# A change to a kernel

A Trainium2 kernel in Tile for eight cores. Each change is traced through the code before it is run; then its result is given, and at the end why.

## The inputs

From the reference program:

~~~python
D_MODEL = 1024
BATCH = 1
SEQ = 1024
DEPTH = 1
BRANCH_WIDTH = D_MODEL // 2
HEAD_DIM = 64
N_BRANCH = 4
CONV_WIDTH_A = BRANCH_WIDTH
CONV_K = 3
NSA_HEADS = BRANCH_WIDTH // HEAD_DIM
NSA_KV_GROUPS = 2
NSA_REP = NSA_HEADS // NSA_KV_GROUPS
NSA_WIDTH = NSA_HEADS * HEAD_DIM
KV_WIDTH = NSA_KV_GROUPS * HEAD_DIM
CMP_BLOCK = 32
CMP_STRIDE = 16
SLC_BLOCK = 64
SLC_TOPN = 16
WIN = 512
Q_BLOCK = 128
NEG = -1e30
FORCE = 1e6
POOL_WINDOWS = (2, 4, 8, 16)
POOL_GROUPS = len(POOL_WINDOWS)
POOL_GROUP_DIM = BRANCH_WIDTH // POOL_GROUPS
POOL_WIDTH = BRANCH_WIDTH
SGU_CHUNK = 128
SGU_GROUPS = 4
SGU_WIDTH = BRANCH_WIDTH
SGU_GROUP_DIM = SGU_WIDTH // SGU_GROUPS
D_FF = 2816
FF_CONV_K = 3
RMS_EPS = 1e-6
IN_SPLITS = (CONV_WIDTH_A, CONV_WIDTH_A, CONV_WIDTH_A, NSA_WIDTH, 6 * KV_WIDTH, 3 * NSA_HEADS,
             POOL_WIDTH, 2 * SGU_WIDTH, N_BRANCH * D_MODEL)
N_IN = sum(IN_SPLITS)
kernel_name = 'hybrid_gated_parallel_mixer'
_drawn_inputs = setup_float32
def setup_float32(seed: int = 0) -> dict:
    key = jax.random.key(0)
    k = jax.random.split(key, 20)
    f32 = jnp.float32
    nrm = lambda kk, shape: jax.random.normal(kk, shape, f32)
    L = DEPTH
    return {
        'x': nrm(k[0], (BATCH, SEQ, D_MODEL)),
        'norm1_g': 1.0 + 0.1 * nrm(k[1], (L, D_MODEL)),
        'w_in': nrm(k[2], (L, D_MODEL, N_IN)) * D_MODEL ** -0.5,
        'conv_a_w': nrm(k[3], (L, CONV_K, CONV_WIDTH_A)) * CONV_K ** -0.5,
        'qk_norm_g': 1.0 + 0.1 * nrm(k[4], (L, 4, HEAD_DIM)),
        'cmp_pe': 0.5 * nrm(k[5], (L, 2, CMP_BLOCK, HEAD_DIM)),
        'cmp_w1': nrm(k[6], (L, 2, CMP_BLOCK * HEAD_DIM, HEAD_DIM)) * (CMP_BLOCK * HEAD_DIM) ** -0.5,
        'cmp_w2': nrm(k[7], (L, 2, HEAD_DIM, HEAD_DIM)) * HEAD_DIM ** -0.5,
        'pool_w': nrm(k[8], (L, POOL_GROUPS, POOL_GROUP_DIM, POOL_GROUP_DIM)) * POOL_GROUP_DIM ** -0.5,
        'pool_scale': 1.0 + 0.1 * nrm(k[9], (L, POOL_WIDTH)),
        'sgu_norm_g': 1.0 + 0.1 * nrm(k[10], (L, SGU_WIDTH)),
        'sgu_w': nrm(k[11], (L, SGU_GROUPS, SGU_CHUNK, SGU_CHUNK)) * SGU_CHUNK ** -0.5,
        'sgu_b': 1.0 + 0.1 * nrm(k[12], (L, SGU_GROUPS, SGU_CHUNK)),
        'w_branch': nrm(k[13], (L, N_BRANCH, BRANCH_WIDTH, D_MODEL)) * BRANCH_WIDTH ** -0.5,
        'w_o': nrm(k[14], (L, D_MODEL, D_MODEL)) * D_MODEL ** -0.5,
        'norm2_g': 1.0 + 0.1 * nrm(k[15], (L, D_MODEL)),
        'w_up': nrm(k[16], (L, D_MODEL, 2 * D_FF)) * D_MODEL ** -0.5,
        'conv_ff_w': nrm(k[17], (L, FF_CONV_K, D_FF)) * FF_CONV_K ** -0.5,
        'w_down': nrm(k[18], (L, D_FF, D_MODEL)) * D_FF ** -0.5,
    }
def setup_float32(seed=0):
    import zlib
    import numpy as np
    out = dict(_drawn_inputs(seed))
    spreads = {}
    factors = {'qk_norm_g': 8.0, 'sgu_norm_g': 2.76}
    for name, (base, spread) in spreads.items():
        noise = np.random.default_rng([zlib.crc32(name.encode()), seed]).standard_normal(out[name].shape)
        drawn = base * np.exp(spread * noise) if base else spread * noise
        out[name] = __import__('jax').numpy.asarray(drawn.astype(out[name].dtype))
    for name, factor in factors.items():
        out[name] = (out[name] * factor).astype(out[name].dtype)
    return out
def setup_inputs():
    return {k: jnp.asarray(v).astype(jnp.bfloat16) for k, v in setup_float32(0).items()}
~~~

## The kernel

This version passes the check below. Parts that the changes do not touch are left out, as marked.

~~~python
import ml_dtypes
import numpy as np
from contextlib import ExitStack
from concourse import bass, mybir
from concourse.libnrt import PhysicalAddress, get_dma_mask_from_physical, logical_to_physical_core_id
F32 = mybir.dt.float32
BF = mybir.dt.bfloat16
ACT = mybir.ActivationFunctionType
OP = mybir.AluOpType
AX = mybir.AxisListType
GROUPS = [list(range(8))]
NEG = -1e30
def input_shard_spec():
    c = ("core_a", "core_b", "hbm")
    return {"conv_ff_w": (None, None, c), "conv_a_w": (None, None, c)}
def _consts():
    p = np.arange(128)[:, None]
    f = np.arange(128)[None, :]
    ident = (p == f).astype(np.float32)
    mu = np.where(f > p, NEG, 0.0)
    mut = np.where(p > f, NEG, 0.0)
    me = np.where(f <= p, NEG, 0.0)
# ... lines 23 to 41 left out
def kernel(tc, ins, outs):
    nc = tc.nc
    out = outs[0]
    V, S, PE, PL = nc.vector, nc.scalar, nc.tensor, nc.gpsimd
# ... lines 46 to 60 left out
    def dma(o, i, eng=None, chain=0, after=None):
        ins_ = (eng or nc.sync).dma_start(out=o, in_=i)
        if after is not None:
            tc.add_manual_dep(ins_.ins, after.ins.name, dep, reason="behind the exchange")
        if chain:
            if len(wq) >= chain:
                tc.add_manual_dep(ins_.ins, wq[-chain].ins.name, dep, reason="throttle")
            wq.append(ins_)
        return ins_
    CH = 3
    with ExitStack() as es:
        cst = es.enter_context(tc.sbuf_pool(name="cst", bufs=1))
        wp = es.enter_context(tc.sbuf_pool(name="wp", bufs=14))
        p1 = ExitStack()
        wk = p1.enter_context(tc.sbuf_pool(name="wk", bufs=1))
        wk2 = p1.enter_context(tc.sbuf_pool(name="wk2", bufs=2))
        ps1 = ExitStack()
        pp = ps1.enter_context(tc.psum_pool(name="pp", bufs=1))
        def mmt(nm="mm"):
            return pp.tile([128, 512], F32, name=nm, tag="mm", bufs=6)
        def tpt(nm="tp"):
            return pp.tile([128, 1024], BF, name=nm, tag="tp", bufs=1)
        xt = cst.tile([128, 1024], BF, name="xt")
        ident = cst.tile([128, 128], BF, name="ident")
        prg = cst.tile([8, 128], BF, name="prg")
        g1t = cst.tile([128, 8], F32, name="g1t")
# ... lines 87 to 89 left out
        prow = cst.tile([64, 128], BF, name="prow")
        V.memset(prow[:], 0.0)
        prf = cst.tile([128, 64], F32, name="prf")
        mhalf = cst.tile([128, 8], F32, name="mhalf")
        scr = cst.tile([128, 8], F32, name="scr")
        def mark():
            with tc.issue_after(cc1.last_trigger.ins):
                gn[0] += 1
                return PL.memset(scr[:, gn[0]:gn[0] + 1], 0.0)
        PL.memset(mhalf[:], -0.5)
        def whalf(nm):
            return wp.tile([128, 2048], BF, name=nm, tag="W")
        def wcols(nm, c0, n, ch=CH, after=None):
            r = []
            for u in range(2):
                v_ = whalf("%s_%d" % (nm, u))[:, 0:4 * n].rearrange("p (k n) -> p k n", k=4)
                dma(v_, w_in[512 * u:512 * u + 512, bass.ds(c0, n) if not isinstance(c0, int) else slice(c0, c0 + n)].rearrange("(k p) n -> p k n", p=128), chain=ch, after=after)
                r += [v_[:, k, :] for k in range(4)]
            return r
        w_kva = wcols("w_kva", 2048, 512, 0)
        w_kvb = wcols("w_kvb", 2560, 280, 0)
        wac = cst.tile([128, 8, 5, 64], BF, name="wac")
        def load_wac(i, **kw):
            c0 = (512, 1024, 0, 2840)[i]
            dma(wac[:, :, i, :], w_in[:, bass.ds(pid * 64 + c0, 64)].rearrange("(k p) n -> p k n", p=128), **kw)
        load_wac(0)
        load_wac(1)
        cmain = cst.tile([128, 5 * 128 + 512 + 1024], BF, name="cmain")
        MU, MUT, ME, MET, TRIL = [cmain[:, i * 128:(i + 1) * 128] for i in range(5)]
        MC = cmain[:, 640:1152].rearrange("p (i n) -> p i n", i=8)
        MCT = cmain[:, 1152:2176]
        aux = cst.tile([128, 28], F32, name="aux")
        anyv = aux[:, 0:8]
        R1 = cst.tile([128, 8, 262], BF, name="R1")
        R2 = cst.tile([128, 8, 384], BF, name="R2")
        H = cst.tile([128, 8, 8, 128], BF, name="H")
        TG = cst.tile([128, 8, 4, 128], BF, name="TG")
        ACr = cst.tile([128, 8, 128], BF, name="ACr")
        OB = cst.tile([128, 8, 64], BF, name="OB")
        KC = cst.tile([128, 128], BF, name="KC")
        RX = R1[0:2, :, 0:128]
        ARs = [R2[:, :, 128 * a:128 * a + 128] for a in range(3)]
        cc1 = es.enter_context(tc.collective(
            replica_groups=GROUPS, shared_outs=[R1[:], R2[:], H[:], TG[:], ACr[:], OB[:]], sems=16))
        V.memset(R2[64:128, :, :], 0.0)
        V.memset(KC[:], 0.0)
        def xchg(cc, i, dst, src, acq, **kw):
            inc = cc.remote_dma_broadcast_einops(dst, src, remote_sem=cc.sems[i], **kw)
            cc.wait_inc(cc.sems[i], inc, acquire=acq)
        A2A = dict(rearrange="R p S f -> S p R f")
        AG = dict(repeat="R p f -> S p R f")
        w1bd = wk.tile([128, 32, 128], BF, name="w1bd", tag="Pm0")
        V.memset(w1bd[0:64, :, 64:128], 0.0)
        PL.memset(w1bd[64:128, :, 0:64], 0.0)
        pe_n = cst.tile([32, 2, 64], BF, name="pe_n")
        w2t = cst.tile([128, 128], BF, name="w2t")
        V.memset(w2t[:], 0.0)
        order = [0, 2, 3, 1]
        tp = tpt()
        PE.transpose(tp[:, 0:8], prg[:], ident[0:8, 0:8])
        V.tensor_copy(g1t[:], tp[:, 0:8])
        g1 = g1t[:].unsqueeze(2)
        st = cst.tile([128, 2], F32, name="st")
        rst = cst.tile([128, 1], F32, name="rst")
        junk = wk.tile([128, 1024], BF, name="junk", tag="t2")
        S.activation(junk[:], xt[:], ACT.Square, accum_out=st[:, 0:1])
        V.tensor_scalar(out=st[:, 1:2], in0=st[:, 0:1], scalar1=1.0 / 1024, scalar2=1e-6, op0=OP.mult, op1=OP.add)
        r0pow = PL.tensor_tensor(out=rst[:], in0=st[:, 1:2], in1=mhalf[:, 0:1], op=OP.pow)
        hn = wk.tile([128, 1024], BF, name="hn", tag="t1")
        V.tensor_scalar(out=hn[:], in0=xt[:], scalar1=rst[:], scalar2=None, op0=OP.mult)
        hT = cst.tile([128, 8, 128], BF, name="hT")
        tph = pp.tile([128, 1024], BF, name="tph", tag="o", bufs=1)
        for k in range(8):
            PE.transpose(tph[:, k * 128:(k + 1) * 128], hn[:, k * 128:(k + 1) * 128], ident[:])
        for u in range(2):
            V.tensor_tensor(out=hT[:, 4 * u:4 * u + 4], in0=tph[:, 512 * u:512 * u + 512].rearrange("p (k s) -> p k s", k=4),
                            in1=g1[:, 4 * u:4 * u + 4].to_broadcast([128, 4, 128]), op=OP.mult)
        xchg(cc1, 2, H[:].rearrange("p r k s -> p r (k s)"), hT[:].rearrange("p k s -> p (k s)"), [H[:]], **AG)
        hsent = mark()
        hM = [hT[:, k, :] for k in range(8)]
        w_q = wcols("w_q", 1536, 512, 0, after=hsent)
        load_wac(2, after=hsent)
        load_wac(3, after=hsent)
        with tc.issue_after(r0pow.ins):
            for r0, src in ((8, ins["norm2_g"][0].rearrange("(k p) -> k p", p=128)),
                            (16, ins["sgu_norm_g"][0].rearrange("(k p) -> k p", p=128)),
# ... lines 176 to 178 left out
            for u in range(2):
                dma(prow[36:39, 64 * u:64 * u + 64], ins["conv_a_w"][0], eng=nc.gpsimd)
        kva, kvb = mmt("kva"), mmt("kvb")
        for k in range(8):
            PE.matmul(kva[:], hM[k], w_kva[k], start=k == 0, stop=k == 7)
        cvn = wk.tile([128, 2, 2, 64], BF, name="cvn")
# ... lines 185 to 187 left out
        B1 = wk.tile([128, 8, 262], BF, name="B1", tag="B1")
        B2 = wk.tile([64, 8, 384], BF, name="B2", tag="B2")
        with tc.issue_after(r0pow.ins):
            PL.memset(B1[:, :, 192:193], 1.0)
            PL.memset(B1[:, :, 257:258], 1.0)
            PL.memset(B1[:, :, 261:262], 0.0)
        tpc = pp.tile([128, 1024], BF, name="tpc", tag="o", bufs=1)
# ... lines 195 to 198 left out
        for g in range(2):
            S.copy(B1[:, 4 * g:4 * g + 4, 128:192], kva[:, 384 + 64 * g:448 + 64 * g].unsqueeze(1).to_broadcast([128, 4, 64]))
        ge = wk.tile([128, 24], F32, name="ge")
        S.activation(ge[:], kvb[:, 256:280], ACT.Exp, scale=-1.0)
        V.tensor_scalar(out=ge[:], in0=ge[:], scalar1=1.0, scalar2=None, op0=OP.add)
        V.reciprocal(ge[:], ge[:])
        V.tensor_copy(B1[:, :, 258:261], ge[:].rearrange("p (h c) -> p h c", h=8))
        V.tensor_copy(B1[:, 0:4, 193:257], kvb[:, 128:192].unsqueeze(1).to_broadcast([128, 4, 64]))
        S.copy(B1[:, 4:8, 193:257], kvb[:, 192:256].unsqueeze(1).to_broadcast([128, 4, 64]))
        xchg(cc1, 0, R1[:], B1[:], [R1[:]], **A2A)
        a2a1 = mark()
        wm = wcols("wm", pid * 512 + 4376, 512, after=a2a1)
# ... lines 211 to 217 left out
        sq = wk.tile([128, 12, 64], F32, name="sq")
        rq = cst.tile([128, 12], F32, name="rq")
        S.activation(sq[:, 8:10, :], kva[:, 256:384].rearrange("p (g d) -> p g d", g=2), ACT.Square)
        S.activation(sq[:, 10:12, :], kvb[:, 0:128].rearrange("p (g d) -> p g d", g=2), ACT.Square)
        def rsq(a, b):
            V.tensor_reduce(out=rq[:, a:b], in_=sq[:, a:b, :], axis=AX.X, op=OP.add)
            V.tensor_scalar(out=rq[:, a:b], in0=rq[:, a:b], scalar1=1.0 / 64, scalar2=1e-6, op0=OP.mult, op1=OP.add)
            PL.tensor_tensor(out=rq[:, a:b], in0=rq[:, a:b], in1=mhalf[:, 0:b - a], op=OP.pow)
        qn = wk.tile([128, 8, 64], BF, name="qn")
        kn = wk.tile([128, 4, 64], BF, name="kn")
        rsq(8, 12)
        V.tensor_tensor(out=kn[:, 0:2, :], in0=kva[:, 256:384].rearrange("p (g d) -> p g d", g=2),
                        in1=rq[:, 8:10].unsqueeze(2).to_broadcast([128, 2, 64]), op=OP.mult)
        V.tensor_tensor(out=kn[:, 2:4, :], in0=kvb[:, 0:128].rearrange("p (g d) -> p g d", g=2),
                        in1=rq[:, 10:12].unsqueeze(2).to_broadcast([128, 2, 64]), op=OP.mult)
        def q_part():
            qps = mmt("qps")
            with tc.issue_after(ac_last[0].ins):
                for k in range(8):
                    q_last = PE.matmul(qps[:], hM[k], w_q[k], start=k == 0, stop=k == 7)
            tp = tpt("tppr")
            with tc.issue_after(q_last.ins):
                PE.transpose(tp[:, 0:64], prow[:], ident[0:64, 0:64])
            V.tensor_copy(prf[:], tp[:, 0:64])
            V.tensor_scalar(out=prf[0:64, 32:33], in0=prf[0:64, 32:33], scalar1=0.125, scalar2=None, op0=OP.mult)
            S.activation(sq[:, 0:8, :], qps[:].rearrange("p (h d) -> p h d", h=8), ACT.Square)
            rsq(0, 8)
            V.tensor_tensor(out=qn[:], in0=qps[:].rearrange("p (h d) -> p h d", h=8),
                            in1=rq[:, 0:8].unsqueeze(2).to_broadcast([128, 8, 64]), op=OP.mult)
            yield
            tpk = tpt("tpk")
            with tc.issue_after(q_last.ins):
                for i in range(4):
                    PE.transpose(tpk[0:64, i * 128:(i + 1) * 128], kn[:, i, :], ident[:])
            for i in range(4):
                ty, g = i // 2, i % 2
                o_, i_ = B2[:, 4 * g:4 * g + 4, 128 + 128 * ty:256 + 128 * ty], tpk[0:64, i * 128:(i + 1) * 128].unsqueeze(1).to_broadcast([64, 4, 128])
                V.tensor_scalar(out=o_, in0=i_, scalar1=prf[0:64, 34 + ty:35 + ty], scalar2=None, op0=OP.mult)
            yield
            yield
            tpq = pp.tile([128, 1024], BF, name="tpq", tag="o", bufs=1)
            for h in range(8):
                PE.transpose(tpq[0:64, h * 128:(h + 1) * 128], qn[:, h, :], ident[:])
            S.activation(B2[:, :, 0:128], tpq[0:64, :].rearrange("p (h s) -> p h s", h=8), ACT.Copy, scale=prf[0:64, 32:33])
            xchg(cc1, 1, R2[0:64], B2[:], [R2[0:64]], **A2A)
            yield
        ACs = wk.tile([128, 8, 128], BF, name="ACs")
        ub = wk.tile([128, 514], F32, name="ub")
        pl = wk.tile([128, 528], F32, name="pl")
        ab = wk.tile([128, 512], F32, name="ab")
        lo, hi = slice(0, 64), slice(64, 128)
        ac_last = [None]
        def br_ac():
            V.memset(ub[0:64, 0:2], 0.0)
            V.memset(pl[64:128, 0:16], 0.0)
            for hb in range(2):
                p_ca = mmt("pca")
                me_, ot = (lo, hi) if hb == 0 else (hi, lo)
                for k in range(8):
                    ac_last[0] = PE.matmul(p_ca[:], wac[:, k, 0:2, :], H[:, 4 * hb:4 * hb + 4, k, :], start=k == 0, stop=k == 7)
                    if k % 4 == 3:
                        yield
                ac = wk.tile([128, 512], F32, name="ac")
# ... lines 281 to 285 left out
            for hb in range(2):
                p_bp = mmt("pbp")
                me_, ot = (lo, hi) if hb == 0 else (hi, lo)
                for k in range(8):
# ... lines 290 to 294 left out
                if hb == 0:
                    S.copy(pl[lo, 0:16], pl[hi, 512:528])
        def mix(a_, b_, na=1, nb=1):
            for n_, _ in enumerate(a_):
                if n_ % na == na - 1:
                    for _i in range(nb):
                        next(b_, None)
        ac_ = br_ac()
        next(ac_)
        next(ac_)
        q_ = q_part()
        mix(ac_, q_)
        for _ in q_:
            pass
# ... lines 309 to 313 left out
        poolw = cst.tile([128, 8, 128], BF, name="poolw")
        swn = cst.tile([128, 4, 128], BF, name="swn")
        bB = cst.tile([128, 4, 128], BF, name="bB")
        wsv = wcols("wsv", 3864, 512, after=a2a2)
        wsu = wcols("wsu", 3352, 512, after=a2a2)
        dma(swn[:], ins["sgu_w"][0].rearrange("g t s -> t g s"), after=a2a2)
        dma(bB[:].rearrange("p g t -> p (g t)"), ins["sgu_b"][0].rearrange("g t -> (g t)").unsqueeze(0).to_broadcast([128, 512]), after=a2a2)
        dma(poolw[64:128], ins["pool_w"][0].rearrange("g (u c) d -> c (g u) d", u=2), after=a2a2)
        hid = wk.tile([128, 64], BF, name="hid")
        def cmp_head():
            S.copy(w1bd[0:64, :, 0:64], w1c[0:64])
            V.tensor_copy(w1bd[64:128, :, 64:128], w1c[64:128])
            peT = cst.tile([128, 32], BF, name="peT")
            tpp = tpt("tpp")
            with tc.issue_after(ac_last[0].ins):
                PE.transpose(tpp[:, 0:32], pe_n[:].rearrange("l j d -> l (j d)"), ident[0:32, 0:32])
            V.tensor_copy(peT[:], tpp[:, 0:32])
            yield
            pb = mmt("pb")
            for l in range(32):
                PE.matmul(pb[:, 0:1], w1bd[:, l, :], peT[:, l:l + 1], start=l == 0, stop=l == 31)
            peb = cst.tile([128, 1], F32, name="peb")
            V.tensor_copy(peb[:], pb[:, 0:1])
            yield
            CT = wk.tile([128, 1024], BF, name="CT", tag="B1")
            V.tensor_copy(CT[:].rearrange("p (r s) -> p r s", r=8), R1[:, :, 0:128])
            hc = mmt("hc")
            for l in range(32):
                PE.matmul(hc[:, 0:63], w1bd[:, l, :], CT[:, l:l + 16 * 62 + 1:16], start=l == 0, stop=l == 31)
            ct = wk.tile([128, 64], F32, name="ct")
            ce = wk.tile([128, 64], F32, name="ce")
            V.tensor_scalar(out=ct[:, 0:63], in0=hc[:, 0:63], scalar1=peb[:], scalar2=None, op0=OP.add)
            S.activation(ce[:, 0:63], ct[:, 0:63], ACT.Exp, scale=-1.0)
            V.tensor_scalar(out=ce[:, 0:63], in0=ce[:, 0:63], scalar1=1.0, scalar2=None, op0=OP.add)
            V.reciprocal(ce[:, 0:63], ce[:, 0:63])
            V.tensor_mul(hid[:, 0:63], ct[:, 0:63], ce[:, 0:63])
            yield
        VC = wk.tile([128, 65], BF, name="VC")
        kcs = wk.tile([64, 64], F32, name="kcs")
        rk = cst.tile([64, 2], F32, name="rk")
        kcn = wk.tile([64, 64], BF, name="kcn")
        with tc.issue_after(r0pow.ins):
            PL.memset(VC[:], 0.0)
            PL.memset(VC[:, 64:65], 1.0)
        def cmp_tail():
            kvc = mmt("kvc")
            PE.matmul(kvc[0:63, 0:128], hid[:, 0:63], w2t[:], start=True, stop=True)
            V.tensor_copy(VC[0:63, 0:64], kvc[0:63, 64:128])
            S.activation(kcs[0:63, :], kvc[0:63, 0:64], ACT.Square, accum_out=rk[0:63, 0:1])
            V.tensor_scalar(out=rk[0:63, 1:2], in0=rk[0:63, 0:1], scalar1=1.0 / 64, scalar2=1e-6, op0=OP.mult, op1=OP.add)
            PL.tensor_tensor(out=rk[0:63, 0:1], in0=rk[0:63, 1:2], in1=mhalf[0:63, 0:1], op=OP.pow)
            V.tensor_scalar(out=kcn[0:63, :], in0=kvc[0:63, 0:64], scalar1=rk[0:63, 0:1], scalar2=None, op0=OP.mult)
            yield
            yield
            tpkc = tpt("tpkc")
            PE.transpose(tpkc[0:64, 0:63], kcn[0:63, :], ident[0:63, 0:63])
            V.tensor_scalar(out=KC[0:64, 0:63], in0=tpkc[0:64, 0:63], scalar1=prf[0:64, 33:34], scalar2=None, op0=OP.mult)
            yield
        OS = wk.tile([128, 8, 64], BF, name="OS")
        def qT(i):
            return R2[:, i, 0:128]
        def smax_chunk(i, typ, j0, j1, dst):
            ps = mmt("smx")
            n = (j1 - j0) * 128
            masks = []
            if j1 - 1 == i:
                masks.append((MU, (i - j0) * 128))
            if typ == 1 and j0 == i - 4:
                masks.append((ME, 0))
            PE.matmul(ps[:, 0:n], qT(i), R2[:, j0:j1, 128 + 128 * typ:256 + 128 * typ],
                      start=True, stop=not masks)
            for a, (m, o) in enumerate(masks):
                PE.matmul(ps[:, o:o + 128], ident[:], m, start=False, stop=a == len(masks) - 1)
            V.tensor_reduce(out=dst, in_=ps[:, 0:n], axis=AX.X, op=OP.max)
        pms = [None, None]
        NMXs = [None, None]
        def att_max(hb):
            pms[hb] = pm = wk2.tile([128, 4, 3, 2], F32, name="pm")
            NMXs[hb] = NMX = wk2.tile([128, 4, 67], BF, name="NMX")
            with tc.issue_after(r0pow.ins):
                PL.memset(NMX[:, :, 0:64], 0.0)
            for qi in range(4):
                i = 4 * hb + qi
                for typ in range(2):
                    lo = 0 if typ == 0 else max(0, i - 4)
                    if hb == 0:
                        smax_chunk(i, typ, lo, i + 1, pm[:, qi, typ, 0:1])
                    else:
                        mid = 4 if typ == 0 else lo + 3
                        smax_chunk(i, typ, lo, mid, pm[:, qi, typ, 0:1])
                        smax_chunk(i, typ, mid, i + 1, pm[:, qi, typ, 1:2])
                    yield
        def att_neg(hb):
            pm, NMX = pms[hb], NMXs[hb]
            nch = 1 + hb
            psc = mmt("psc")
            for qi in range(4):
                i = 4 * hb + qi
                PE.matmul(psc[:, qi * 64:(qi + 1) * 64], qT(i), KC[:, 0:64], start=True, stop=False)
                PE.matmul(psc[:, qi * 64:(qi + 1) * 64], ident[:], MC[:, i, :], start=False, stop=True)
            V.tensor_reduce(out=NMX[:, :, 66:67], in_=psc[:, 0:256].rearrange("p (q n) -> p q n", q=4),
                            axis=AX.X, op=OP.max, negate=True)
            V.tensor_reduce(out=NMX[:, :, 64:66], in_=pm[:, :, 0:2, 0:nch], axis=AX.X, op=OP.max, negate=True)
            yield
            pn = mmt("pn")
            for qi in range(4):
                PE.matmul(pn[0:67, qi * 128:(qi + 1) * 128], NMX[:, qi, :], ident[:], start=True, stop=True)
            V.tensor_copy(R2[64:67, 4 * hb:4 * hb + 4, 0:128], pn[64:67, :].rearrange("p (q s) -> p q s", q=4))
            yield
        Pms = [None, None]
        Pcs = [None, None]
        def att_exp(hb):
            Pms[hb] = Pm = wk.tile([128, 2, 4 * hb + 4, 512], BF, name="Pm%d" % hb, tag="Pm%d" % hb)
            Pcs[hb] = Pc = wk2.tile([128, 512], BF, name="Pc")
            for j in range(4 * hb + 4):
                for typ in range(2):
                    i0 = max(j, 4 * hb)
                    i1 = 4 * hb + 4 if typ == 0 else min(4 * hb + 4, j + 5)
                    if i1 <= i0:
                        continue
                    a, b = (i0 - 4 * hb) * 128, (i1 - 4 * hb) * 128
                    ps = mmt("sT")
                    masks = []
                    if i0 == j:
                        masks.append((MUT, a))
                    if typ == 1 and i1 == j + 5:
                        masks.append((MET, b - 128))
                    PE.matmul(ps[:, a:b], R2[:, j, 128 + 128 * typ:256 + 128 * typ], R2[:, i0:i1, 0:128],
                              start=True, stop=not masks)
                    for c, (m, o) in enumerate(masks):
                        PE.matmul(ps[:, o:o + 128], ident[:], m, start=False, stop=c == len(masks) - 1)
                    S.activation(Pm[:, typ, j, a:b], ps[:, a:b], ACT.Exp)
                    yield
            ps = mmt("sTc")
            PE.matmul(ps[:], KC[:], R2[:, 4 * hb:4 * hb + 4, 0:128], start=True, stop=False)
            PE.matmul(ps[:], ident[:], MCT[:, 512 * hb:512 * hb + 512], start=False, stop=True)
            S.activation(Pc[:], ps[:], ACT.Exp)
            yield
        def att_pv(hb):
            Pm, Pc = Pms[hb], Pcs[hb]
            for qp in range(2):
                po = pp.tile([128, 2, 3, 65], F32, name="po", tag="o", bufs=1)
                i0 = 4 * hb + 2 * qp
                for u in range(2):
                    i = i0 + u
                    qs = slice((2 * qp + u) * 128, (2 * qp + u + 1) * 128)
                    for typ in range(2):
                        lo = 0 if typ == 0 else max(0, i - 4)
                        for j in range(lo, i + 1):
                            PE.matmul(po[:, u, 1 + typ, :], Pm[:, typ, j, qs], R1[:, j, 128 + 65 * typ:193 + 65 * typ],
                                      start=j == lo, stop=j == i)
                    PE.matmul(po[:, u, 0, :], Pc[:, qs], VC[:], start=True, stop=True)
                    yield
                cf = wk2.tile([128, 2, 3], F32, name="cf")
                V.reciprocal(cf[:], po[:, :, :, 64])
                V.tensor_mul(cf[:], cf[:], R1[:, i0:i0 + 2, 258:261])
                V.tensor_mul(cf[:, :, 0:1], cf[:, :, 0:1], anyv[:, i0:i0 + 2].unsqueeze(2))
                ow = wk2.tile([128, 2, 3, 64], F32, name="ow")
                V.tensor_tensor(out=ow[:].rearrange("p u b d -> p (u b) d"),
                                in0=po[:].rearrange("p u b d -> p (u b) d")[:, :, 0:64],
                                in1=cf[:].rearrange("p u b -> p (u b)").unsqueeze(2).to_broadcast([128, 6, 64]), op=OP.mult)
                oo = wk2.tile([128, 2, 64], F32, name="oo")
                PL.tensor_add(oo[:], ow[:, :, 0, :], ow[:, :, 1, :])
                PL.tensor_add(OS[:, i0:i0 + 2, :], oo[:], ow[:, :, 2, :])
                yield
        brT = [None] * 4
        def br_d():
            tpw = tpt("tpw")
            for g in range(4):
                PE.transpose(tpw[:, g * 128:(g + 1) * 128], swn[:, g, :], ident[:])
            WT = cst.tile([128, 4, 128], BF, name="WT")
            V.tensor_tensor(out=WT[:], in0=tpw[:, 0:512].rearrange("p (g t) -> p g t", g=4),
                            in1=TRIL.unsqueeze(1).to_broadcast([128, 4, 128]), op=OP.mult)
            psv, psu = mmt("psv"), mmt("psu")
            for k in range(8):
                PE.matmul(psv[:], hM[k], wsv[k], start=k == 0, stop=k == 7)
                if k % 4 == 3:
                    yield
            for c in range(4):
                for k in range(8):
                    PE.matmul(psu[:, c * 128:(c + 1) * 128], wsu[k][:, c * 128:(c + 1) * 128], hM[k], start=k == 0, stop=k == 7)
                yield
            vg = wk.tile([128, 512], F32, name="vg")
            S.activation(vg[:], psv[:], ACT.Gelu)
            uT = wk.tile([128, 4, 128], BF, name="uT")
            S.activation(uT[:].rearrange("p c s -> p (c s)"), psu[:], ACT.Gelu)
            ms = cst.tile([128, 4], F32, name="ms")
            vsq = wk.tile([128, 512], BF, name="vsq")
            S.activation(vsq[:], vg[:], ACT.Square, accum_out=ms[:, 0:1])
            V.tensor_scalar(out=ms[:, 1:2], in0=ms[:, 0:1], scalar1=1.0 / 512, scalar2=1e-6, op0=OP.mult, op1=OP.add)
            PL.tensor_tensor(out=ms[:, 2:3], in0=ms[:, 1:2], in1=mhalf[:, 0:1], op=OP.pow)
            vb = wk.tile([128, 512], BF, name="vb")
            V.tensor_scalar(out=vb[:], in0=vg[:], scalar1=ms[:, 2:3], scalar2=None, op0=OP.mult)
            yield
            yield
            ps = mmt("pmix")
            for g in range(4):
                PE.matmul(ps[:, g * 128:(g + 1) * 128], vb[:, g * 128:(g + 1) * 128], WT[:, g, :], start=True, stop=True)
            mx = wk.tile([128, 4, 128], F32, name="mx")
            for g in range(4):
                V.scalar_tensor_tensor(out=mx[:, g, :], in0=ps[:, g * 128:(g + 1) * 128], scalar=prf[:, 16 + g:17 + g],
                                       in1=bB[:, g, :], op0=OP.mult, op1=OP.add)
            odT = cst.tile([128, 4, 128], BF, name="odT")
            V.tensor_mul(odT[:], mx[:], uT[:])
            brT[3] = odT
            yield
        def br_ac_vec():
            t1 = wk.tile([128, 528], F32, name="t1", tag="t1")
            t2 = wk.tile([128, 528], F32, name="t2", tag="t2")
            PL.tensor_add(t1[:, 1:528], pl[:, 1:528], pl[:, 0:527])
            y = wk.tile([128, 512], F32, name="ya")
            S.activation(y[:], ub[:, 0:512], ACT.Copy, scale=prf[:, 36:37])
            V.scalar_tensor_tensor(out=y[:], in0=ub[:, 1:513], scalar=prf[:, 37:38], in1=y[:], op0=OP.mult, op1=OP.add)
            V.scalar_tensor_tensor(out=y[:], in0=ub[:, 2:514], scalar=prf[:, 38:39], in1=y[:], op0=OP.mult, op1=OP.add)
            yield
            for u, r_ in ((0, lo), (1, hi)):
                V.tensor_tensor(out=ACs[0:64, 4 * u:4 * u + 4, :].rearrange("p r s -> p (r s)"), in0=ab[r_], in1=y[r_], op=OP.mult)
            for a_, b_, s_, c_ in ((t2, t1, 2, 8), (t1, t2, 4, 9), (t2, t1, 8, 10)):
                n0 = 2 * s_ - 1
                V.scalar_tensor_tensor(out=a_[:, n0:528], in0=b_[:, n0 - s_:528 - s_], scalar=aux[:, c_:c_ + 1],
                                       in1=b_[:, n0:528], op0=OP.mult, op1=OP.add)
            yield
            sc_ = wk.tile([128, 16], F32, name="sc_")
            V.tensor_tensor(out=sc_[hi], in0=t2[hi, 16:32], in1=aux[hi, 12:28], op=OP.mult)
            for u, r_ in ((0, hi), (1, lo)):
                V.scalar_tensor_tensor(out=ACs[hi, 4 * u:4 * u + 4, :].rearrange("p r s -> p (r s)"), in0=t2[r_, 16:528],
                                       scalar=aux[r_, 11:12], in1=pl[r_, 16:528], op0=OP.mult, op1=OP.subtract)
            V.tensor_tensor(out=ACs[hi, 0, 0:16], in0=sc_[hi], in1=pl[hi, 16:32], op=OP.subtract)
            xchg(cc1, 3, ACr[:], ACs[:], [ACr[:]], **A2A)
            yield
        def gates(i):
            TS = wk.tile([128, 8, 2, 128], BF, name="TS%d" % i, tag="B%d" % (i + 1))
            for b in range(2):
                for hb in range(2):
                    ps = mmt("pg")
                    for k in range(8):
                        PE.matmul(ps[:], wm[k][:, (2 * i + b) * 128:(2 * i + b + 1) * 128], H[:, 4 * hb:4 * hb + 4, k, :], start=k == 0, stop=k == 7)
                        if k % 4 == 3:
                            yield
                    S.activation(TS[:, 4 * hb:4 * hb + 4, b, :], ps[:].rearrange("p (r s) -> p r s", r=4), ACT.Tanh, scale=0.5)
            xchg(cc1, 4 + i, TG[:, :, 2 * i:2 * i + 2, :].rearrange("p r b s -> p r (b s)"), TS[:].rearrange("p r b s -> p r (b s)"), [TG[:]], **A2A)
            yield
        def post_ac():
            oaT = cst.tile([128, 4, 128], BF, name="oaT")
            for u in range(2):
                V.tensor_copy(oaT[64 * u:64 * u + 64], ACr[0:64, u:8:2, :])
            brT[0] = oaT
            ps = mmt("pc")
            for r in range(8):
                PE.matmul(ps[:, (r // 2) * 128:(r // 2 + 1) * 128], poolw[64:128, r, :], ACr[64:128, r, :],
                          start=r % 2 == 0, stop=r % 2 == 1)
            ocT = cst.tile([128, 4, 128], BF, name="ocT")
            V.tensor_tensor(out=ocT[:], in0=ps[:].rearrange("p (g s) -> p g s", g=4),
                            in1=prf[:, 20:24].unsqueeze(2).to_broadcast([128, 4, 128]), op=OP.mult)
            brT[2] = ocT
            yield
        M = cst.tile([128, 8, 128], F32, name="M")
        Mb = cst.tile([128, 8, 128], BF, name="Mb")
        tms = cst.tile([128, 2, 4, 128], F32, name="tms")
        wbs = {}
        def load_wb(br):
            r = []
            for u in range(2):
                v_ = whalf("wb%d%d" % (br, u))[:].rearrange("p (k n) -> p k n", k=2)
                dma(v_, ins["w_branch"][0, br, 256 * u:256 * u + 256, :].rearrange("(k p) n -> p k n", p=128), chain=CH)
                r += [v_[:, 0, :], v_[:, 1, :]]
            wbs[br] = r
        def merge(n_):
            br = order[n_]
            wb = wbs[br]
            for dh in range(2):
                pb_ = mmt("pbr")
                for dt_ in range(4):
                    for k in range(4):
                        c0 = (4 * dh + dt_) * 128
                        PE.matmul(pb_[:, dt_ * 128:(dt_ + 1) * 128], wb[k][:, c0:c0 + 128], brT[br][:, k, :], start=k == 0, stop=k == 3)
                yield
                g_ = TG[:, 2 * br + dh, :, :]
                p4 = pb_[:].rearrange("p (d s) -> p d s", d=4)
                ms_ = M[:, 4 * dh:4 * dh + 4, :]
                if n_ == 0:
                    V.scalar_tensor_tensor(out=ms_, in0=g_, scalar=1.0, in1=p4, op0=OP.add, op1=OP.mult)
                else:
                    tm = tms[:, dh]
                    V.scalar_tensor_tensor(out=tm, in0=g_, scalar=1.0, in1=p4, op0=OP.add, op1=OP.mult)
                    dst = Mb[:, 4 * dh:4 * dh + 4, :] if n_ == 3 else ms_
                    (V if n_ == 3 else PL).tensor_add(dst, ms_, tm)
        for br in order:
            load_wb(br)
        wo = []
        for hf in range(2):
            r = []
            for u in range(2):
                v_ = whalf("wo%d%d" % (hf, u))[:].rearrange("p (k n) -> p k n", k=4)
                dma(v_, ins["w_o"][0, 512 * u:512 * u + 512, 512 * hf:512 * hf + 512].rearrange("(k p) n -> p k n", p=128), chain=CH)
                r += [v_[:, k, :] for k in range(4)]
            wo.append(r)
        def chain_(*gs):
            for g in gs:
                yield from g
        def run(main, fill, every):
            n = 0
            for _ in main:
                n += 1
                if n % every == 0:
                    next(fill, None)
        for _ in br_ac_vec():
            pass
        cmp_ = chain_(cmp_head(), cmp_tail())
        fill = chain_(gates(0), gates(1), br_d(), post_ac(), merge(0), merge(1), merge(2))
        for _ in range(2):
            next(fill)
        mix(chain_(att_max(0), cmp_, att_max(1), att_neg(0), att_neg(1)), fill)
        mix(chain_(att_exp(0), att_pv(0), att_exp(1), att_pv(1)), fill, 2)
        xchg(cc1, 6, OB[:], OS[:], [OB[:]], **A2A)
        for _ in fill:
            pass
        obT = cst.tile([128, 4, 128], BF, name="obT")
        tpo = tpt("tpo")
        for c in range(4):
            PE.transpose(tpo[:, c * 128:(c + 1) * 128], OB[:, 2 * c:2 * c + 2, :].rearrange("p h d -> p (h d)"), ident[:])
        V.tensor_copy(obT[:].rearrange("p c s -> p (c s)"), tpo[:, 0:512])
        brT[1] = obT
        p1.close()
        wf = es.enter_context(tc.sbuf_pool(name="wf", bufs=1, reuse_waits="tile"))
        wu = wf.tile([128, 8, 2, 352], BF, name="wu")
        for i in range(2):
            dma(wu[:, :, i, :], w_up[:, bass.ds(pid * 352 + 2816 * i, 352)].rearrange("(k p) n -> p k n", p=128), chain=CH)
        Hf = H[:].rearrange("p r k s -> p (r k s)")
        H2 = [Hf[:, 4096 * i:4096 * i + 4096].rearrange("p (r k s) -> p r k s", r=8, k=4) for i in range(2)]
        FO = [Hf[:, 4096 * i:4096 * i + 4096].rearrange("p (r f) -> p r f", r=8) for i in range(2)]
        for _ in merge(3):
            pass
        x2 = wf.tile([128, 1024], F32, name="x2")
        x2b = wf.tile([128, 1024], BF, name="x2b")
        jk2 = wf.tile([128, 1024], BF, name="jk2")
        s2 = cst.tile([128, 8], F32, name="s2")
        x2T = wf.tile([128, 8, 128], BF, name="x2T")
        ones2 = cst.tile([2, 128], BF, name="ones2")
        V.memset(ones2[:], 1.0)
        for hf in range(2):
            cs = slice(hf * 512, (hf + 1) * 512)
            ps = mmt("pwo")
            for k in range(8):
                PE.matmul(ps[:], Mb[:, k, :], wo[hf][k], start=k == 0, stop=k == 7)
            V.scalar_tensor_tensor(out=x2b[:, cs], in0=ps[:], scalar=0.5, in1=xt[:, cs], op0=OP.mult, op1=OP.add)
            tp2 = tpt("tp2")
            for k in range(4):
                PE.transpose(tp2[:, k * 128:(k + 1) * 128], x2b[:, hf * 512 + k * 128:hf * 512 + (k + 1) * 128], ident[:])
            V.tensor_tensor(out=x2T[:, 4 * hf:4 * hf + 4, :], in0=tp2[:, 0:512].rearrange("p (k s) -> p k s", k=4),
                            in1=prf[:, 8 + 4 * hf:12 + 4 * hf].unsqueeze(2).to_broadcast([128, 4, 128]), op=OP.mult)
            V.scalar_tensor_tensor(out=x2[:, cs], in0=ps[:], scalar=0.5, in1=xt[:, cs], op0=OP.mult, op1=OP.add)
            S.activation(jk2[:, cs], x2[:, cs], ACT.Square, accum_out=s2[:, hf:hf + 1])
            xchg(cc1, 7 + hf, H2[hf].rearrange("p r k s -> p r (k s)"),
                 x2T[:, 4 * hf:4 * hf + 4, :].rearrange("p k s -> p (k s)"), [H2[hf]], **AG)
        h2_sent = mark()
        V.tensor_add(s2[:, 2:3], s2[:, 0:1], s2[:, 1:2])
        V.tensor_scalar(out=s2[:, 3:4], in0=s2[:, 2:3], scalar1=1.0 / 1024, scalar2=1e-6, op0=OP.mult, op1=OP.add)
        PL.tensor_tensor(out=s2[:, 4:5], in0=s2[:, 3:4], in1=mhalf[:, 0:1], op=OP.pow)
        rhl = cst.tile([128, 2], BF, name="rhl")
        V.tensor_copy(rhl[:, 0:1], s2[:, 4:5])
        V.tensor_sub(rhl[:, 1:2], s2[:, 4:5], rhl[:, 0:1])
        pr = mmt("pr")
        PE.matmul(pr[0:2, 0:128], rhl[:], ident[:], start=True, stop=True)
        rr = cst.tile([2, 128], BF, name="rr")
        V.tensor_copy(rr[:], pr[0:2, 0:128])
        xchg(cc1, 9, RX, rr[:], [RX], **AG)
        ps1.close()
        ps2 = es.enter_context(tc.psum_pool(name="ps2", bufs=1, reuse_waits="tile"))
        MT = ((0, 128), (128, 128), (256, 96))
        cfw = cst.tile([128, 3, 3], BF, name="cfw")
        cff = cst.tile([128, 3, 3], F32, name="cff")
# ... lines 686 to 698 left out
        dn = [ps2.tile([128, 512], F32, name="dn%d" % i) for i in range(3)]
        RB = wf.tile([128, 1024], F32, name="RB")
        def fmm(nm):
            return ps2.tile([128, 512], F32, name=nm, tag="fmm", bufs=5)
        banks = {}
        def up_mm(a, hb, kh):
            m0, mn = MT[a]
            if kh == 0:
                banks[a, hb] = (fmm("fg"), fmm("fu"))
            for u in range(2):
                for k in range(4):
                    PE.matmul(banks[a, hb][u][0:mn, :], wu[:, 4 * kh + k, u, m0:m0 + mn], H2[kh][:, 4 * hb:4 * hb + 4, k, :],
                              start=kh == 0 and k == 0, stop=kh == 1 and k == 3)
        gss, ATs = {}, {}
        def up_tail(a, hb):
            m0, mn = MT[a]
            pg, pu = banks[a, hb]
            if hb == 0:
                gss[a] = wf.tile([128, 1026], F32, name="gs", bufs=2)
                ATs[a] = wf.tile([128, 8, 128], BF, name="AT", bufs=2)
# ... lines 719 to 722 left out
            y = wf.tile([128, 512], F32, name="fy", bufs=2)
# ... lines 724 to 726 left out
            sy = wf.tile([128, 512], F32, name="fsy", bufs=2)
# ... lines 728 to 750 left out
        def to_rank0(i, c0, n, src):
            fo = FO[c0 // 512][:, :, c0 % 512:c0 % 512 + n]
            for arm in tc.SwitchCoreId([mybir.EngineType.Pool, mybir.EngineType.SP], n=128):
                r = arm.logical % 8
                root = PhysicalAddress.from_phys(logical_to_physical_core_id(arm.logical - r))
                def mask(c):
                    return get_dma_mask_from_physical(logical_to_physical_core_id(arm.logical - r + c), root.phys)
# ... lines 758 to 760 left out
                else:
                    cc1.wait_inc(cc1.sems[i], sum(bin(mask(c)).count("1") for c in range(1, 8)), acquire=[fo])
                    dma(o3[:, 0, c0:c0 + n], src)
                    dma(o3[:, 1:8, c0:c0 + n], fo[:, 1:8, :])
        pieces = ((0, 512), (512, 256), (768, 256))
        last = [None]
        def down(i, a):
# ... lines 768 to 775 left out
            if a == 2:
                fin = wf.tile([128, n], BF, name="fin%d" % i)
# ... lines 778 to 782 left out
~~~

## The check

Each version is built for the chip and then run in the instruction-level simulator with its race detector on. The run must end, and the outputs must be finite and agree with the reference within bounds. A version can fail by a data race, a semaphore race, a deadlock, NaN or inf, wrong values, a read of memory that it has not written, or a refusal by the build. The simulator fills memory that was never written with NaN and refuses most reads of bytes that still belong to an earlier tile. Tile gives a tile its slot at its first write; tiles of one tag take their slots in the order in which the code first writes them, while other ready work may be reordered; a deadlock over slots is found when the kernel is built. The race detector takes semaphore waits and drains, with what follows from them, as order. Queue order serves between TensorE's matmuls and transposes, except in the row-tile case below; on another engine it does not order a compute instruction's write after an earlier compute instruction's read, whatever the distance. It also counts as data races, when nothing orders them, two engines on one PSUM bank and 32-partition quadrant, reads included; two matmuls from different row tiles of one tiling mode into one bank and quadrant; and two Pool instructions in which different Q7 cores both read or both write the same 16 partitions, the cores being counted from each operand's start partition. A wait on an engine's compute instruction covers its earlier compute instructions. Most reads of SBUF or PSUM bytes last written under another tensor's name are refused, padding included.

## Change 1, to the kernel above

~~~diff
--- before.py
+++ after.py
@@ -145,6 +145,8 @@
         w2t = cst.tile([128, 128], BF, name="w2t")
         V.memset(w2t[:], 0.0)
         order = [0, 2, 3, 1]
+        ident2 = cst.tile([128, 128], BF, name="ident2")
+        V.tensor_scalar(out=ident2[:], in0=ident[:], scalar1=2.0, scalar2=None, op0=OP.mult)
         tp = tpt()
         PE.transpose(tp[:, 0:8], prg[:], ident[0:8, 0:8])
         V.tensor_copy(g1t[:], tp[:, 0:8])
@@ -240,6 +242,7 @@
                 PE.transpose(tp[:, 0:64], prow[:], ident[0:64, 0:64])
             V.tensor_copy(prf[:], tp[:, 0:64])
             V.tensor_scalar(out=prf[0:64, 32:33], in0=prf[0:64, 32:33], scalar1=0.125, scalar2=None, op0=OP.mult)
+            V.tensor_scalar(out=prf[:, 8:16], in0=prf[:, 8:16], scalar1=0.5, scalar2=None, op0=OP.mult)
             S.activation(sq[:, 0:8, :], qps[:].rearrange("p (h d) -> p h d", h=8), ACT.Square)
             rsq(0, 8)
             V.tensor_tensor(out=qn[:], in0=qps[:].rearrange("p (h d) -> p h d", h=8),
@@ -332,21 +335,22 @@
             pb = mmt("pb")
             for l in range(32):
                 PE.matmul(pb[:, 0:1], w1bd[:, l, :], peT[:, l:l + 1], start=l == 0, stop=l == 31)
-            peb = cst.tile([128, 1], F32, name="peb")
-            V.tensor_copy(peb[:], pb[:, 0:1])
-            yield
-            CT = wk.tile([128, 1024], BF, name="CT", tag="B1")
+            peb = cst.tile([128, 2], F32, name="peb")
+            V.tensor_copy(peb[:, 0:1], pb[:, 0:1])
+            V.tensor_scalar(out=peb[:, 1:2], in0=pb[:, 0:1], scalar1=0.5, scalar2=None, op0=OP.mult)
+            yield
+            CT = wk.tile([128, 1024], BF, name="CT", tag="t1")
             V.tensor_copy(CT[:].rearrange("p (r s) -> p r s", r=8), R1[:, :, 0:128])
+            yield
             hc = mmt("hc")
             for l in range(32):
                 PE.matmul(hc[:, 0:63], w1bd[:, l, :], CT[:, l:l + 16 * 62 + 1:16], start=l == 0, stop=l == 31)
             ct = wk.tile([128, 64], F32, name="ct")
-            ce = wk.tile([128, 64], F32, name="ce")
-            V.tensor_scalar(out=ct[:, 0:63], in0=hc[:, 0:63], scalar1=peb[:], scalar2=None, op0=OP.add)
-            S.activation(ce[:, 0:63], ct[:, 0:63], ACT.Exp, scale=-1.0)
-            V.tensor_scalar(out=ce[:, 0:63], in0=ce[:, 0:63], scalar1=1.0, scalar2=None, op0=OP.add)
-            V.reciprocal(ce[:, 0:63], ce[:, 0:63])
-            V.tensor_mul(hid[:, 0:63], ct[:, 0:63], ce[:, 0:63])
+            th = wk.tile([128, 64], F32, name="th")
+            S.activation(th[:, 0:63], hc[:, 0:63], ACT.Tanh, scale=0.5, bias=peb[:, 1:2])
+            V.tensor_scalar(out=ct[:, 0:63], in0=hc[:, 0:63], scalar1=peb[:, 0:1], scalar2=0.5, op0=OP.add, op1=OP.mult)
+            V.scalar_tensor_tensor(out=hid[:, 0:63], in0=th[:, 0:63], scalar=1.0, in1=ct[:, 0:63], op0=OP.add, op1=OP.mult)
+            yield
             yield
         VC = wk.tile([128, 65], BF, name="VC")
         kcs = wk.tile([64, 64], F32, name="kcs")
@@ -452,7 +456,7 @@
         def att_pv(hb):
             Pm, Pc = Pms[hb], Pcs[hb]
             for qp in range(2):
-                po = pp.tile([128, 2, 3, 65], F32, name="po", tag="o", bufs=1)
+                po = mmt("po")[:, 0:390].rearrange("p (u b d) -> p u b d", u=2, b=3)
                 i0 = 4 * hb + 2 * qp
                 for u in range(2):
                     i = i0 + u
@@ -470,11 +474,11 @@
                 V.tensor_mul(cf[:, :, 0:1], cf[:, :, 0:1], anyv[:, i0:i0 + 2].unsqueeze(2))
                 ow = wk2.tile([128, 2, 3, 64], F32, name="ow")
                 V.tensor_tensor(out=ow[:].rearrange("p u b d -> p (u b) d"),
-                                in0=po[:].rearrange("p u b d -> p (u b) d")[:, :, 0:64],
+                                in0=po.rearrange("p u b d -> p (u b) d")[:, :, 0:64],
                                 in1=cf[:].rearrange("p u b -> p (u b)").unsqueeze(2).to_broadcast([128, 6, 64]), op=OP.mult)
                 oo = wk2.tile([128, 2, 64], F32, name="oo")
-                PL.tensor_add(oo[:], ow[:, :, 0, :], ow[:, :, 1, :])
-                PL.tensor_add(OS[:, i0:i0 + 2, :], oo[:], ow[:, :, 2, :])
+                V.tensor_add(oo[:], ow[:, :, 0, :], ow[:, :, 1, :])
+                V.tensor_add(OS[:, i0:i0 + 2, :], oo[:], ow[:, :, 2, :])
                 yield
         brT = [None] * 4
         def br_d():
@@ -620,11 +624,17 @@
         for _ in br_ac_vec():
             pass
         cmp_ = chain_(cmp_head(), cmp_tail())
-        fill = chain_(gates(0), gates(1), br_d(), post_ac(), merge(0), merge(1), merge(2))
+        g_ = chain_(gates(0), gates(1))
+        d_ = br_d()
         for _ in range(2):
-            next(fill)
-        mix(chain_(att_max(0), cmp_, att_max(1), att_neg(0), att_neg(1)), fill)
-        mix(chain_(att_exp(0), att_pv(0), att_exp(1), att_pv(1)), fill, 2)
+            next(g_)
+        mix(att_max(0), g_)
+        mix(cmp_, g_)
+        mix(chain_(att_max(1), att_neg(0), att_neg(1)), d_)
+        fill = chain_(d_, g_, post_ac(), merge(0), merge(1), merge(2))
+        mix(att_exp(0), fill, 4)
+        mix(att_exp(1), att_pv(0), 4)
+        mix(att_pv(1), fill, 4)
         xchg(cc1, 6, OB[:], OS[:], [OB[:]], **A2A)
         for _ in fill:
             pass
@@ -645,27 +655,38 @@
         for _ in merge(3):
             pass
         x2 = wf.tile([128, 1024], F32, name="x2")
-        x2b = wf.tile([128, 1024], BF, name="x2b")
         jk2 = wf.tile([128, 1024], BF, name="jk2")
         s2 = cst.tile([128, 8], F32, name="s2")
         x2T = wf.tile([128, 8, 128], BF, name="x2T")
         ones2 = cst.tile([2, 128], BF, name="ones2")
         V.memset(ones2[:], 1.0)
+        rows = [mmt("pwo%d" % hf) for hf in range(2)]
+        def row_mm(k0):
+            for hf in range(2):
+                for k in range(k0, k0 + 4):
+                    PE.matmul(rows[hf][:], Mb[:, k, :], wo[hf][k], start=k == 0, stop=k == 7)
+        row_mm(0)
+        for hf in range(2):
+            pT = mmt("pT")
+            for dt_ in range(4):
+                d0 = dt_ * 128
+                o_ = pT[:, d0:d0 + 128]
+                PE.matmul(o_, xt[:, 512 * hf + d0:512 * hf + d0 + 128], ident2[:], start=True, stop=False)
+                for k in range(8):
+                    t_last = PE.matmul(o_, wo[hf][k][:, d0:d0 + 128], Mb[:, k, :], start=False, stop=k == 7)
+                d_i = 4 * hf + dt_
+                if dt_ % 2:
+                    S.activation(x2T[:, d_i, :], o_, ACT.Copy, scale=prf[:, 8 + d_i:9 + d_i])
+                else:
+                    V.tensor_scalar(out=x2T[:, d_i, :], in0=o_, scalar1=prf[:, 8 + d_i:9 + d_i], scalar2=None, op0=OP.mult)
+            xchg(cc1, 7 + hf, H2[hf].rearrange("p r k s -> p r (k s)"),
+                 x2T[:, 4 * hf:4 * hf + 4, :].rearrange("p k s -> p (k s)"), [H2[hf]], **AG)
+        with tc.issue_after(t_last.ins):
+            row_mm(4)
         for hf in range(2):
             cs = slice(hf * 512, (hf + 1) * 512)
-            ps = mmt("pwo")
-            for k in range(8):
-                PE.matmul(ps[:], Mb[:, k, :], wo[hf][k], start=k == 0, stop=k == 7)
-            V.scalar_tensor_tensor(out=x2b[:, cs], in0=ps[:], scalar=0.5, in1=xt[:, cs], op0=OP.mult, op1=OP.add)
-            tp2 = tpt("tp2")
-            for k in range(4):
-                PE.transpose(tp2[:, k * 128:(k + 1) * 128], x2b[:, hf * 512 + k * 128:hf * 512 + (k + 1) * 128], ident[:])
-            V.tensor_tensor(out=x2T[:, 4 * hf:4 * hf + 4, :], in0=tp2[:, 0:512].rearrange("p (k s) -> p k s", k=4),
-                            in1=prf[:, 8 + 4 * hf:12 + 4 * hf].unsqueeze(2).to_broadcast([128, 4, 128]), op=OP.mult)
-            V.scalar_tensor_tensor(out=x2[:, cs], in0=ps[:], scalar=0.5, in1=xt[:, cs], op0=OP.mult, op1=OP.add)
+            V.scalar_tensor_tensor(out=x2[:, cs], in0=rows[hf][:], scalar=0.5, in1=xt[:, cs], op0=OP.mult, op1=OP.add)
             S.activation(jk2[:, cs], x2[:, cs], ACT.Square, accum_out=s2[:, hf:hf + 1])
-            xchg(cc1, 7 + hf, H2[hf].rearrange("p r k s -> p r (k s)"),
-                 x2T[:, 4 * hf:4 * hf + 4, :].rearrange("p k s -> p (k s)"), [H2[hf]], **AG)
         h2_sent = mark()
         V.tensor_add(s2[:, 2:3], s2[:, 0:1], s2[:, 1:2])
         V.tensor_scalar(out=s2[:, 3:4], in0=s2[:, 2:3], scalar1=1.0 / 1024, scalar2=1e-6, op0=OP.mult, op1=OP.add)
~~~

### Trace

1. The diff, hunk by hunk.
 - `ident2`: new `cst` tile, 128x128 BF, 256 bytes per partition, written by VectorE from `ident`.
 - `q_part`: `prf[:, 8:16]` multiplied by 0.5 in place.
 - `cmp_head`: `peb` becomes two columns, `CT` moves from tag "B1" to "t1", `ce` gives way to `th`, Tanh replaces Exp and reciprocal, and two yields are added.
 - `att_pv`: `po` moves from PSUM tag "o" to an "mm" bank viewed as 2x3x65.
 - `att_pv`: the two adds into `oo` and `OS` move from Pool to VectorE.
 - Driver: `g_`, `d_` and `fill` become separate generators, combined by six `mix` calls.
 - Tail: `x2b` and `tp2` go; `rows` and `pT` take two "mm" banks each, `x2T` is written from `pT`, and `row_mm(4)` follows `t_last`.

2. `ident2`. It reads `ident`, which the transpose of `prg` right after it also reads. SBUF grows by 256 bytes and loses the 2048 of `x2b`. Closed.

3. `prf[:, 8:16]`. Is it scaled before it is filled? `V.tensor_copy(prf[:], tp[:, 0:64])` comes first. The printed users of columns 8 to 15 are the old `x2T` line and the new ones, so halving affects only those. With `pT` holding twice x plus the w_o product, half of it times norm2 equals (x + 0.5 product) times norm2, as before.

4. `CT` on "t1". The tag carries `hn` (2048 bytes), `t1` (2112) and now `CT` (2048). `for _ in br_ac_vec(): pass` is exhausted before `cmp_` starts, so the three are first written in the order hn, t1, CT, and no later `t1` write waits behind `CT`. The "B1" tag now holds B1 then TS0. No slot cycle.

5. Tanh arithmetic. `th` = tanh(0.5 hc + 0.5 peb), `ct` = 0.5 (hc + peb), `hid` = (th + 1) ct, which is z sigmoid(z). `peb[:, 1:2]` is written from `pb` before use. Each VectorE instruction has at most one PSUM tensor input, the limit the Trainium skill's PSUM page gives. Columns 0:63 match the later reads of `hid[:, 0:63]`.

6. `po` in a bank. 390 fp32 fit in 512. The groups in the bank are opened and closed one after another, on disjoint columns, so a later `start` clears bits of groups already finished and not their data. The reciprocal reads column 64 of the 4-D view, and `po.rearrange` acts on a view with the same axes. The "mm" tag has six banks; a `po` is held over several yields next to "sT" tiles, each of which is released by its own Exp. No circular wait appears.

7. Trips of the generators, using `n_ % na == na - 1` and `nb=1`.
 - gates: each of four banks yields twice, plus one after the exchange: 9 per call, 18 for `g_`. Two `next(g_)` are made, then `att_max(0)` yields 8.
 - `cmp_`: head yields after peT, after peb, after CT and twice at the end, 5; tail 3; together 8. So `g_` gets 2 + 8 + 8 = 18 calls, reaching the last yield of `gates(1)`. Exchanges 4 and 5 are issued.
 - `att_max(1)` 8, `att_neg(0)` 2, `att_neg(1)` 2: 12 calls to `d_`, which has 2 + 4 + 2 + 1 = 9 yields. `brT[3]` is set, and `next(b_, None)` absorbs the excess.
 - `KC` is complete before `att_neg`, since `cmp_` ended in an earlier mix.

8. `mix(att_exp(0), fill, 4)`. j runs over 0 to 3 with two types, 8 yields, plus one: 9. Calls fall at n_ = 3 and 7. `fill` passes through the finished `d_` and `g_` to `post_ac`, then to the first yield of `merge(0)`. `fill` is drained later by `for _ in fill: pass`, so a short count there is harmless.

9. `mix(att_exp(1), att_pv(0), 4)`. Does the fill side finish here? `att_exp(1)`: j = 0 to 7. Type 0 always has i1 = 8. Type 1 has i0 = max(j, 4) and i1 = min(8, j + 5): at j = 0 that is 4 to 5, at j = 3 it is 4 to 8, at j = 7 it is 7 to 8. None is skipped, so 16 yields plus the one after `Pc`: 17. Calls fall at n_ = 3, 7, 11, 15: four.
 `att_pv(0)`: per `qp`, one yield inside `for u` for u = 0 and u = 1, then one after the `OS` add: 3, or 6 over both. Call 1 runs qp 0, u 0. Call 2 runs qp 0, u 1. Call 3 runs the reciprocal, `ow`, `oo` and `V.tensor_add(OS[:, i0:i0 + 2, :], ...)` with i0 = 0. Call 4 runs qp 1, u 0 and stops.
 Calls 5 and 6 are needed for qp 1, u 1 and for the write of `OS[:, 2:4, :]`.

10. Is that generator advanced anywhere else? It is an unnamed argument of this `mix`, and `mix` has no drain after its loop. The next line is `mix(att_pv(1), fill, 4)`, a different generator, which writes i0 = 4 and 6. The old driver had `att_pv(0)` in the main chain, where every yield was consumed. So `OS[:, 0:2]`, `OS[:, 4:6]` and `OS[:, 6:8]` are written and `OS[:, 2:4]` never is.

11. Who else writes `OS`? It is made by `wk.tile([128, 8, 64], BF, name="OS")`, its own tag with one slot, and no memset of it is printed. `xchg(cc1, 6, OB[:], OS[:], [OB[:]], **A2A)` sends all eight blocks. The bytes for blocks 2 and 3 (128 to 255 in elements of each partition) are read unwritten. The cores that receive them would carry them through `OB` into the `tpo` transpose, `obT` and `merge(3)`.

12. The abandoned `po`. Its matmuls for u 0 all have `stop` on their last trip and nothing reads the bank; the instructions traced end there, so no wait is left open.

13. Tail. `rows` opens two banks with k = 0 to 3; `pT` groups are in other banks, so their `start` does not clear those bits; `row_mm(4)` continues with `start` false and closes at k = 7. `rows` and `pT` together need four of six banks. The `pT` operands: `xt` columns as stationary (tokens on partitions) times `ident2` give twice the transposed x, and `wo` times `Mb[:, k, :]` gives the product transposed. ScalarE and VectorE read one bank on alternate quarters while TensorE writes others; Tile serializes same-bank pairs of engines. `xt` remains intact for the `x2` line. Nothing found.

14. Weighing. The arithmetic, banks and tags of the other hunks hold. The four calls against six yields in step 9 are fixed while the code is traced, so the fault is present on every schedule: exchange 6 reads a quarter of `OS` that no instruction wrote. It should show at that DMA as a read of never-written memory; NaN travelling onward from the same bytes is the other form it could take.

Verdict before the run: it reads memory that it has not written, or goes out of bounds (chance of passing: 3 in 100).

### Result

The version read memory that it had not written, or went out of bounds.

~~~text
concourse.bass_interp.WorkerFailure: Worker process crashed during simulation: 1 (exit code 1), 2 (exit code 1), 3 (exit code 1), 4 (exit code 1), 5 (exit code 1), 6 (exit code 1), 7 (exit code 1), 8 (exit code 1)
Worker 1 raised RuntimeError: Attempt to read data for sbuf tensor OS_380 (id: 68) accessed memory that's uninitialized
(The other workers' errors are in this exception's `raised`, and on stderr.)
~~~

## Trying a fix

Steps 9 to 11 found this fault: the message's `OS_380` is the tile `OS`, whose blocks 2 and 3 stay unwritten after four calls of `att_pv(0)`, and all eight workers stop. The repair must make the two missing calls before exchange 6; the other side generators are drained or exhausted.

~~~diff
--- before.py
+++ after.py
@@ -634,5 +634,8 @@
         fill = chain_(d_, g_, post_ac(), merge(0), merge(1), merge(2))
         mix(att_exp(0), fill, 4)
-        mix(att_exp(1), att_pv(0), 4)
+        pv0 = att_pv(0)
+        mix(att_exp(1), pv0, 4)
+        for _ in pv0:
+            pass
         mix(att_pv(1), fill, 4)
         xchg(cc1, 6, OB[:], OS[:], [OB[:]], **A2A)
~~~

The loop makes calls 5 and 6, so `OS[:, 2:4, :]` is written before `xchg(cc1, 6, ...)` reads the tile, and the interleave of change 1 stays. The second `po` is now released by its readers, and the "mm" tag keeps its six banks. SBUF totals do not change. The open risk is a fault in the tail with `rows` and `pT`, which the crash may have hidden; its banks and values were recounted and hold. Chance of passing: 88 in 100.

The patched version passed the check.

The run confirms that the two remaining calls were what was missing; the patched version was not run on a chip. The patch cures the fault: every pair of blocks in `OS` is now written before the exchange. Every hunk of the change stays. Calls 5 and 6, which change 1 never made, are now traced after `att_exp(1)` and not interleaved with it. `mix(att_exp(1), pv0, 2)` would by count offer eight calls inside the mix. No run tested the tail hunk alone.

## Why change 1 failed

The rule is that of `mix`: it loops over its first argument and makes `nb` calls on the second after every `na` trips, with no drain. A generator passed second without a name is lost at the point where the calls end, and the instructions after that point are never emitted.

In the passing kernel both `att_pv` calls stood in the main chain, which runs to its end.

A chip would be harmed (not run): by the code, blocks 2 and 3 would be sent as whatever the bytes held, and reach `obT` and the output.

The trace in hindsight. The deciding steps 9, 10 and 11 hold. The result settles step 14's open alternative: the read itself was refused, and no NaN was reported. It also settles, for `OS`, that no left-out line filled it, which step 11 had put only as "no memset of it is printed". The other hunks, closed in steps 2 to 7 and 13, are kept unaltered by the patched version, so its pass supports those closings in the simulator.

To carry over. When a generator that emits needed writes is moved from the consumed side of an interleaving helper to the filler side, check that it gets all the calls it needs before its output is read: either a drain makes the rest, or a count of its yields against its calls shows that the last needed write is reached.
